# A change to a kernel

A Trainium2 kernel in raw Bass. Each change is traced through the code before it is run; then its result is given, and at the end why.

## The inputs

From the reference program:

~~~python
D_MODEL = 1024
BATCH = 1
SEQ = 256
DEPTH = 2
N_A_LAYERS = DEPTH // 2
N_B_LAYERS = DEPTH - N_A_LAYERS
D_FF = 4 * D_MODEL
NORM_EPS = 1e-6
CHUNK = 128
SGU_WIDTH = D_MODEL
SGU_GROUPS = 8
SGU_GROUP_DIM = SGU_WIDTH // SGU_GROUPS
N_HEADS = 16
N_KV_HEADS = 4
HEADS_PER_GROUP = N_HEADS // N_KV_HEADS
HEAD_DIM = D_MODEL // N_HEADS
CMP_BLOCK = 32
CMP_STRIDE = 16
CMP_HIDDEN = 4 * HEAD_DIM
SEL_BLOCK = 64
N_SELECT = 16
WINDOW = 512
Q_BLOCK = 16
N_BRANCH = 3
FORCE_SCORE = 1e4
DEPTH_2 = 1
GRID_W = 64
CTX_LEN = 256
D_MIX = D_MODEL
GLA_WIDTH = D_MIX // 2
GLA_HEADS = 4
GLA_DV = GLA_WIDTH // GLA_HEADS
GLA_DK = GLA_DV // 2
GLA_QK = GLA_HEADS * GLA_DK
GLA_LOWRANK = 16
GLA_TAU = 16.0
GLA_CHUNK = 64
SC_WIDTH = D_MIX - GLA_WIDTH
D_FF_2 = 2816
EPS = 1e-6
COL_K = 0
COL_V = COL_K + GLA_QK
COL_AF = COL_V + GLA_WIDTH
COL_AB = COL_AF + GLA_LOWRANK
COL_Q = COL_AB + GLA_LOWRANK
COL_OG = COL_Q + GLA_QK
COL_SB = COL_OG + GLA_WIDTH
COL_SC = COL_SB + SC_WIDTH
def setup_inputs(seed=0):
    out = dict(first_inputs(seed))
    for name, value in second_inputs(seed + 1).items():
        if name != "x":
            out[name + "_2"] = value
    return out
def setup_inputs(seed=0):
    import zlib
    import numpy as np
    out = dict(_drawn_inputs(seed))
    spreads = {}
    factors = {'a_ln_b': 3.484,
     'cmp_b1': 5.343,
     'cmp_b2': 3.077,
     'ctx_2': 3.372,
     'b_ada_2': 4.681,
     'g_post_mix_2': 3.356,
     'g_post_ffn_2': 3.361,
     'b_af_2': 5.338,
     'b_ab_2': 5.387,
     'g_head_2': 8.0,
     'b_sc_2': 32.502,
     'b_cf_2': 8.0}
    for name, (base, spread) in spreads.items():
        noise = np.random.default_rng([zlib.crc32(name.encode()), seed]).standard_normal(out[name].shape)
        drawn = base * np.exp(spread * noise) if base else spread * noise
        out[name] = jnp.asarray(drawn.astype(out[name].dtype))
    for name, factor in factors.items():
        out[name] = (out[name] * factor).astype(out[name].dtype)
    return out
~~~

## The kernel

This version passes the check below. Parts that the changes do not touch are left out, as marked.

~~~python
import concourse.bass as bass
from concourse import mybir
F32 = mybir.dt.float32
F32R = mybir.dt.float32r
BF16 = mybir.dt.bfloat16
I8 = mybir.dt.int8
ALU = mybir.AluOpType
ACT = mybir.ActivationFunctionType
AX = mybir.AxisListType
P = 128
T = 256
D = 1024
KT = D // P
EPS = 1e-6
NEG = -1e30
CH = 2048
# ... lines 17 to 26 left out
        self.src, self.kind, self.order = [], [], []
        self.nm, self.na, self.ab, self.um = [], [], [], []
        self.width = []
        self.bank = []
        self.turn = 0
    def restart(self):
        self.turn = 0
    def m(self, src, mids=1, width=CH):
# ... lines 35 to 50 left out
    def last_use(self, bank, before=None):
        n = len(self.bank) if before is None else before
        return max([v + 1 for v in range(n) if self.bank[v] == bank], default=0)
def cols(w, c0, n=256):
    return w.rearrange("(k p) n -> p k n", p=P)[:, :, c0:c0 + n]
def rows(w, r0, n=2):
    return w.rearrange("(k p) n -> p k n", p=P)[:, r0:r0 + n, :]
def build(nc, I, out, upto="ffn2"):
# ... lines 59 to 63 left out
    BATCH = [(0, 0), (0, 2048), (0, 3072), (1, 0), (0, 5120), ("kv", 0), (1, 2048), (1, 3072), (1, 5120),
             (2, 0), (2, 2048), (2, 3072), (2, 5120)]
    S0, G0A, S0B, S1, G0B, SKV, G1A, S1B, G1B, S2, G2A, S2B, G2B = range(13)
    CTX = 13
# ... lines 68 to 74 stand in the diff
        return sum(CHUNKS[v] for v in range(b + 1) if on_pe(v) == on_pe(b))
    def sums_before(b):
        return sum(not on_pe(v) for v in range(b))
    def ada_load():
        a = len(pl.na)
        b = max(v for v in range(13) if FIRST[v] <= a)
        w, c0 = BATCH[b]
# ... lines 82 to 87 left out
    def ada_loads(n):
        for _ in range(n):
            ada_load()
    ada_loads(8)
# ... lines 92 to 98 stand in the diff
                M_U.append(pl.m(cols(I["a_w_in"][0], 256 * (j - 4))))
# ... lines 100 to 107 stand in the diff
        pl.restart()
# ... lines 109 to 118 left out
    if has("attn"):
        pl.restart()
# ... lines 121 to 134 stand in the diff
    if has("gla"):
# ... lines 136 to 177 left out
    hh, hl = hcat[:, :, 0, :], hcat[:, :, 1, :]
# ... lines 179 to 188 left out
    ident = sb("ident", [P, P])
    onesm = sb("onesm", [P, P])
    one1 = sb("one1", [P, 256])
# ... lines 192 to 197 stand in the diff
    coef = sb("coef", [P, 14, KT])
# ... lines 199 to 227 left out
    wT = r("wT", [P, 8, P])
# ... lines 229 to 236 left out
    v_tm = rK("v_tm", [P, 2, D])
    u_fm = rK("u_fm", [P, KT, T])
    vrow = sb("vrow", [P, 6, P], F32, oS + 16384)
# ... lines 240 to 244 left out
    NC, NCP, HD, NG, NH = 15, 16, 64, 4, 16
# ... lines 246 to 269 left out
    qT = sb("qT", [P, KT, T], F32, oK)
    pp = [sb("pp_even", [P, 2, 768], F32, oK + 8192), sb("pp_odd", [P, 2, 768], F32, oS + 16384)]
    bsh = [sb(f"bsh{j}", [P, NG, T], F32, oS + 8192 + 4096 * j) for j in range(2)]
    pts = sb("pts", [P, 2, 1024], F32, oS + 8192)
# ... lines 274 to 326 left out
    ps = [banks[:, 512 * i:512 * i + 512] for i in range(8)]
    sems = {}
    def sem(name):
        if name not in sems:
            sems[name] = nc.alloc_semaphore(name)
        return sems[name]
# ... lines 333 to 345 left out
    BIAS = [C_ADAB + {0: 0, 1: 48, "kv": 96, 2: 112}[w] + c0 // P for w, c0 in BATCH]
    (A_N0, G_N1, A_N2, G_N3, A_KV, A_N4, G_N5, A_N6, G_N7, A_N8, A_N9, G_N10, A_N11, G_N12) = range(14)
    COEFS = {S0: (A_N0, C_NORM[0][0]), G0A: (G_N1, C_NORM[0][1]), S0B: (A_N2, C_NORM[0][2]), G0B: (G_N3, C_NORM[0][3]),
             S1: (A_N4, C_NORM[1][0]), SKV: (A_KV, C_KVN), G1A: (G_N5, C_NORM[1][1]), S1B: (A_N6, C_NORM[1][2]),
# ... lines 350 to 356 stand in the diff
    s_yb, s_sqy, s_tmp, s_x = sem("y_bank_complete"), sem("y_squares"), sem("y_scaled"), sem("x_ready")
    s_sqx, s_xn, s_xT = sem("x_squares"), sem("x_normed"), sem("x_transposed")
    s_t, s_hh, s_h = sem("modulated"), sem("h_hi_ready"), sem("h_ready")
# ... lines 360 to 362 left out
    s_wsT, s_wTc, s_wT = sem("ws_transposed"), sem("ws_copied"), sem("ws_masked")
    s_mix, s_oa = sem("mixed"), sem("gmlp_out_split")
# ... lines 365 to 369 left out
    s_blk, s_hid, s_w2, s_kv = sem("cmp_blocks_split"), sem("cmp_hidden"), sem("cmp_second"), sem("keys_values_ready")
# ... lines 371 to 378 stand in the diff
    s_ctx, s_sqc, s_cn, s_cT = sem("ctx_loaded"), sem("ctx_squares"), sem("ctx_normed"), sem("ctx_transposed")
# ... lines 380 to 392 left out
    U_GMLP, U_FF0, U_ATT, U_FF1, U_GLA, U_FF2 = range(6)
    N_UPD = [0, 1, 2, 3, 4, 5, 6][stage_n]
    GAIN_BANKS = {U_GMLP: (4, 5), U_FF0: (4, 4), U_ATT: (4, 5), U_FF1: (4, 4), U_GLA: (4, 5), U_FF2: (7, 5)}
    NPAIR = NH // 2
# ... lines 397 to 399 left out
    def score_psum(hp, qt, br):
        c0 = [P * qt, (NCP + P) * qt + NCP][br == 0]
# ... lines 402 to 404 left out
    def o_psum(qt, h, br):
        c0 = (3 * (h % 2) + br) * HD1
# ... lines 407 to 422 left out
    with block:
# ... lines 424 to 427 left out
        def _(sp):
# ... lines 429 to 442 left out
            for row, src in ((0, v8(I["c"][0])), (8, v8(I["c_2"][0])), (16, v8(I["c_ctx_2"])),
                             (24, I["norm_g"].rearrange("l i (r p) -> (l i r) p", p=P)), (88, v8(I["kv_norm_g"]))):
                sp.dma_start(vrow[row:row + src.shape[0], 0, :], src).then_inc(s_crow, 16)
            for n in range(NN):
                if n == 2:
                    sp.dma_start(x[:, :, :], x_rows).then_inc(s_x0, 16)
                if n == pl.nm[M_V[3]]:
                    sp.dma_start(ws[:, :, :], I["a_w_s"][0].rearrange("g t s -> t g s")).then_inc(s_gm, 16)
                    sp.dma_start(bs_b[:, :, :], I["a_b_s"][0:1].broadcast_to([P, 8, P])).then_inc(s_gm, 16)
                    sp.dma_start(lng[:, :], I["a_ln_g"][0:1].broadcast_to([P, D])).then_inc(s_gm, 16)
                    sp.dma_start(lnb[:, :], I["a_ln_b"][0:1].broadcast_to([P, D])).then_inc(s_gm, 16)
                load(n)
            for tt in range(2):
                if N_UPD:
                    sp.wait_ge(s_x, 4 * (N_UPD - 1) + 2 * tt + 2)
                else:
                    sp.wait_ge(s_x0, 16)
# ... lines 460 to 462 left out
        def _(act):
            chain = [0]
            def link(ins):
                ins.then_inc(a_ch, 1)
                chain[0] += 1
# ... lines 468 to 474 stand in the diff
# ... lines 475 to 490 left out
            def hi(m):
# ... lines 492 to 495 left out
                act.activation(whi[:, m % SPL, 0:w], raw[:, pl.nm[m] % RAW, 0:w], ACT.Copy).then_inc(s_hi, 1)
            def splits(upto_m):
                while split_next[0] < min(upto_m, NM):
                    hi(split_next[0])
                    split_next[0] += 1
            def ada_row(b):
                ada_rows_ready(act, b)
                if b:
                    act.wait_ge(s_col, b)
                act.activation(stage[:, :], ps[ADA_BANK][:, :], ACT.Copy).then_inc(s_row, 1)
            def gain_row(u, half):
# ... lines 507 to 509 left out
                act.activation(gain[:, 512 * half:512 * half + 512], ps[GAIN_BANKS[u][half]][:, :], ACT.Copy).then_inc(s_gain, 1)
# ... lines 511 to 544 left out
            def modulate(o, c, shift, transposed, banks=X_BANKS):
                act.wait_ge(s_mod, (S2 if shift == CTX else shift) + 1)
                for kt in range(KT):
                    if kt % 2 == 0:
                        act.wait_ge(transposed[0], transposed[1] + kt // 2 + 1)
                    if o:
                        act.wait_ge(s_h, 8 * (o - 1) + kt + 1)
# ... lines 552 to 559 left out
            if has("gmlp"):
# ... lines 561 to 566 left out
                for j in range(4):
                    m = M_U[j]
# ... lines 569 to 580 stand in the diff
                splits(M_AO[3] + 3)
                ada_row(S0B)
                y_squares(U_GMLP, M_AO[3])
            def ffn(f, u):
                m0, c0 = M_FF[f], 16 * f
                u0 = pl.um[m0]
                def epi(c):
                    m = m0 + (2 * c - 1 if c else 0)
                    act.wait_ge(s_mm, m + 1)
                    if c0 + c > 0:
                        act.wait_ge(s_fh, c0 + c)
                        act.wait_ge(s_fsq, c0 + c)
                    act.activation(fr[:, :], ps[pl.bank[u0 + c]][:, :], ACT.Relu).then_inc(s_mid, 1)
                    act.wait_ge(s_mid, u0 + c + 1)
                    if c0 + c > 0:
                        act.wait_ge(s_fact, c0 + c)
# ... lines 597 to 617 left out
            if has("attn"):
# ... lines 619 to 630 left out
                def evac(m, dst, view):
                    act.wait_ge(s_mm, m + 1)
                    act.activation(dst, view(mid_of(m)), ACT.Copy).then_inc(s_mid, 1)
                two = lambda b: b[:, :].rearrange("p (k t) -> p k t", k=2)
                act.wait_ge(s_h, 32)
# ... lines 636 to 652 left out
                evac(M_VS, v_s[:, :, :, 0:HD], vals)
# ... lines 654 to 670 stand in the diff
                                act.activation(hid[:, j, nt, :], ps[2 + j][:, WIN * nt:WIN * nt + WIN], ACT.Gelu_apprx_tanh,
                                               bias=vec[:, C_B1 + 2 * j + nt:C_B1 + 2 * j + nt + 1]).then_inc(s_hid, 1)
                act.wait_ge(s_mm, M_GT + 1)
# ... lines 674 to 676 left out
                def exps(h):
                    p, hp = h // 2, h % 2
                    if hp == 0:
                        act.wait_ge(s_cx, p + 1)
                        c_ = pcm[:, p % 2, :, :, 0:NCP]
                        act.activation(c_, c_, ACT.Exp, scale=HD ** -0.5)
                    act.wait_ge(s_nb, h + 1)
                    for qt in range(2):
                        for br in range(2):
                            c = 2 * qt + br
# ... lines 687 to 726 stand in the diff
                y_squares(U_ATT, M_BO[3])
# ... lines 728 to 734 left out
            if has("gla"):
# ... lines 736 to 744 left out
                two = lambda b: b[:, :].rearrange("p (k t) -> p k t", k=2)
# ... lines 746 to 845 left out
        def _(dve):
# ... lines 847 to 888 left out
            def splits(upto_m):
                while split_next[0] < min(upto_m, NM):
                    n = next_load[0]
                    if pl.kind[n] == "M":
                        lo(pl.order[n])
                        split_next[0] += 1
                    elif not on_pe(pl.ab[pl.order[n]]):
                        mac(pl.order[n])
                    next_load[0] += 1
# ... lines 898 to 939 left out
            def split_h(o, dh, dl):
                def low(kt):
                    dve.wait_ge(s_hh, 8 * o + kt + 1)
                    dve.tensor_tensor(dl[:, kt, :], t32[:, kt, :], dh[:, kt, :], ALU.subtract).then_inc(s_h, 1)
# ... lines 944 to 949 left out
            def gain_diag(u, c):
                if u:
                    dve.wait_ge(s_x, 4 * u)
                d_ = tmp[:, :, :].rearrange("p a (k n) -> p (a k) n", n=P)
                dve.tensor_tensor(d_, ident[:, :].rearrange("p (a n) -> p a n", a=1).broadcast_to([P, KT, P]),
                                  coef[:, c, :].rearrange("p (k a) -> p k a", a=1).broadcast_to([P, KT, P]), ALU.mult).then_inc(s_diag, 1)
# ... lines 956 to 961 left out
            def mods(b):
                dve.wait_ge(s_col, b + 1)
                n = 8 if b in GATES else 16
                grid = lambda a: a.rearrange("p (g n) -> p g n", n=4)
                bias = grid(vec[:, BIAS[b]:BIAS[b] + n])
                if b == S2:
                    dve.tensor_tensor(grid(mod[:, CTX, 0:n]), ada_sums(b, 1), bias, ALU.add)
                dve.tensor_tensor(grid(mod[:, b, 0:n]), ada_sums(b), bias, ALU.add).then_inc(s_read, 1)
                dve.wait_ge(s_read, b + 1)
                if b == S2:
# ... lines 972 to 980 stand in the diff
            dve.tensor_copy(sel4[:, :].rearrange("p (g c) -> p g c", c=2), marks[:, :, 0:2])
            dve.tensor_tensor(sel2[:, :], marks[:, 0:2, 0], marks[:, 2:4, 0], ALU.add).then_inc(s_sel, 1)
# ... lines 983 to 985 left out
# ... lines 986 to 998 stand in the diff
                    if j == 3:
                        for b in range(2):
                            dve.wait_ge(s_wsT, b + 1)
                            dve.tensor_copy(wT[:, 4 * b:4 * b + 4, :], ps[b][:, :].rearrange("p (g t) -> p g t", g=4)).then_inc(s_wTc, 1)
                    if j == 4:
                        dve.wait_ge(s_mid, pl.um[M_V[3]] + 1)
                        dve.wait_ge(s_gm, 64)
                        for tt in range(2):
                            for f in range(2):
                                link(dve.bn_stats(bst[:, tt, f, :], v_tm[:, tt, 512 * f:512 * f + 512]))
                        link(dve.bn_aggr(mv[:, 0, :], bst[:, 0, :, :]))
# ... lines 1010 to 1015 stand in the diff
                link(dve.scalar_tensor_tensor(out=lr[:, 2, :], in0=lr[:, 3, :], scalar=1.5, in1=lr[:, 1, :], op0=ALU.add, op1=ALU.mult))
                for tt in range(2):
                    link(dve.tensor_scalar(v_tm[:, tt, :], v_tm[:, tt, :], mv[:, tt, 0:1], lr[:, 2, tt:tt + 1], ALU.subtract, ALU.mult))
# ... lines 1019 to 1026 stand in the diff
                for b in range(4):
                    dve.wait_ge(s_mix, b + 1)
# ... lines 1029 to 1035 stand in the diff
                dve.wait_ge(s_oa, 4)
                splits(M_AO[3] + 3)
                update_x(U_GMLP)
            def ffn(f, u, gain_of):
                m0, c0 = M_FF[f], 16 * f
                mid0 = pl.um[m0]
                def epi(c):
# ... lines 1043 to 1046 left out
                    dve.wait_ge(s_fh, c0 + c + 1)
                    dve.wait_ge(s_fsq, c0 + c + 1)
                    dve.tensor_tensor(flo[:, c % 3, :], fm[:, :], fhi[:, c % 3, :], ALU.subtract).then_inc(s_fact, 1)
# ... lines 1050 to 1057 stand in the diff
                        link(dve.scalar_tensor_tensor(out=sv[:, 1, :], in0=ssc[:, :, 1], scalar=0.25 / D, in1=sv[:, 1, :],
# ... lines 1059 to 1071 left out
            if has("ffn0"):
# ... lines 1073 to 1075 left out
                splits(M_FF[0] + 3)
# ... lines 1077 to 1083 stand in the diff
                splits(M_VW + 1)
                def compress(j):
# ... lines 1086 to 1089 left out
                    for half in range(2):
                        src = bsh[j][:, :, 16 * half:16 * half + 240].rearrange("p g (c i two) -> p i g c two", c=NC, two=2)[:, :, :, :, 0]
# ... lines 1092 to 1096 left out
                    dve.tensor_copy(bw[j][:, 32 * WIN:32 * WIN + P - WIN], one1[:, 0:P - WIN])
# ... lines 1098 to 1107 stand in the diff
                dve.tensor_scalar(kc[:, :, 0:NC], ps[0][:, 0:60].rearrange("p (g c) -> p g c", g=NG), b2k[:, 0:1], None, ALU.add)\
                   .then_inc(s_kv, 1)
                bias = b2v[0:64, :].rearrange("p (a n) -> p a n", a=1).broadcast_to([64, NG, HD])
# ... lines 1111 to 1114 left out
                dve.wait_ge(s_mid, pl.um[M_GT] + 1)
# ... lines 1116 to 1122 left out
                def scores_out(h):
                    p, hp = h // 2, h % 2
                    if hp == 0:
                        dve.wait_ge(s_S, p + 1)
                        if p >= 2:
                            dve.wait_ge(s_T, 2 * p - 2)
                        c_ = pcm[:, p % 2, :, :, 0:NCP]
                        for i in range(2):
                            ins = dve.tensor_tensor(c_[:, i, :, :], cmp_psum[:, i, :, :], cmm[:, :, :], ALU.add)
                        link(ins)
                        c4 = pcm[:, p % 2, :, :, :].rearrange("p h t n -> p (h t) n")[:, :, 0:NCP]
                        link(dve.tensor_reduce(cmx[:, :], c4, AX.X, ALU.max))
                        m4 = cmx[:, :].rearrange("p (n a) -> p n a", a=1).broadcast_to([P, 4, NCP])
                        dve.tensor_tensor(c4, c4, m4, ALU.subtract).then_inc(s_cx, 1)
                    for qt in range(2):
                        for br in range(2):
                            c = 2 * qt + br
                            ins = dve.tensor_tensor_reduce(pp[p % 2][:, hp, part(qt, br)], score_psum(hp, qt, br),
                                                           cmask[:, P * (1 - qt):T], 1.0, -3e38, ALU.add, ALU.max,
                                                           mx[:, p % 2, hp, c:c + 1])
# ... lines 1143 to 1156 stand in the diff
                    link(dve.tensor_tensor(cf[:, :, :], rec[:, :, :], gate[:, :, 6 * p:6 * p + 6], ALU.mult))
                    om6 = om[:, :, :, :, :].rearrange("p t h b d -> p t (h b) d")
                    for qt in range(2):
# ... lines 1160 to 1165 stand in the diff
                    link(dve.tensor_tensor(flat(osum), om4[:, :, 0, :], om4[:, :, 1, :], ALU.add))
                    if p >= 2:
                        dve.wait_ge(s_oT, p - 1)
                    dve.tensor_tensor(flat(o_tm[:, p % 2, :, :, :]), flat(osum), om4[:, :, 2, :], ALU.add).then_inc(s_osum, 1)
                def low(p):
                    dve.wait_ge(s_oev, p + 1)
# ... lines 1172 to 1191 stand in the diff
                gain_diag(U_ATT, G_N5)
# ... lines 1193 to 1199 left out
            if has("gla"):
# ... lines 1201 to 1236 left out
                row = lambda a, k: a[:, k, :].rearrange("p (r w) -> p r w", w=64)
# ... lines 1238 to 1249 left out
                def fill(n):
                    dve.wait_ge(s_lev, n + 1)
                    for par in range(2):
                        src = ps[2 * (n % 2) + par][:, :].rearrange("p (c i) -> p c i", i=P)
# ... lines 1254 to 1341 left out
        def _(pe):
            def ada_bank_free(b):
                if b:
                    pe.wait_ge(s_read, b)
            def ada_chunk(a):
                b = pl.ab[a]
                i, c = a - FIRST[b], 0 if b < S2 else 1
                full(pe, pl.na[a])
                if i == 0:
                    ada_bank_free(b)
                for g in range(4):
                    w = raw[:, pl.na[a] % RAW, 512 * g:512 * g + 512]
                    k = 2 * i + g // 2 if b in GATES else i
                    mm = pe.matmul(ps[ADA_BANK][32 * g:32 * g + 32, :], cpad[:, c, k, :], w, start=i == 0, stop=i == CHUNKS[b] - 1)
                mm.then_inc(s_ada, 1)
            chunks = [0]
            def ada_chunks(n):
                for a in range(chunks[0], chunks[0] + n):
                    if on_pe(pl.ab[a]):
                        ada_chunk(a)
                chunks[0] += n
            def ada_sum(b):
                if not on_pe(b):
                    pe.wait_ge(s_mac, engine_count(b))
                    ada_bank_free(b)
                    for g in range(2 if b in GATES else 4):
                        mm = pe.matmul(ps[ADA_BANK][32 * g:32 * g + 32, :], one32[:, :], acc[b in GATES][:, 512 * g:512 * g + 512],
                                       start=True, stop=True)
                    mm.then_inc(s_sum, 1)
            def ada_cols(b):
                pe.wait_ge(s_row, b + 1)
                sel, w = (sel4[:, :], 8) if b not in GATES else (sel2[:, :] if on_pe(b) else sel4[:, 0:4:2], 2)
                for n in range(4):
                    mm = pe.matmul(ps[ADA_BANK][:, w * n:w * n + w], stage[:, P * n:P * n + P], sel, start=True, stop=True)
                mm.then_inc(s_col, 1)
# ... lines 1377 to 1448 left out
            def linear_mid(m, ah, al, tm=False, o=None):
                u = pl.um[m]
                split_ready(m)
                mid_free(u)
                bank = ps[pl.bank[u]]
                if o is not None:
                    mm = first_product(m, bank, ah, al, o, tm)
                elif tm:
                    mm = token_major(m, bank, ah, al)
                else:
                    mm = feature_major(m, bank, ah, al)
                mm.then_inc(s_mm, 1)
# ... lines 1461 to 1487 left out
            def ffn(f, o, u):
                m0, c0 = M_FF[f], 16 * f
# ... lines 1490 to 1492 left out
                def ff_out(c):
                    m = m0 + (2 * c + 2 if c < 15 else 31)
                    pe.wait_ge(s_fact, c0 + c + 1)
# ... lines 1496 to 1501 left out
# ... lines 1502 to 1509 stand in the diff
                    if c == 15:
# ... lines 1511 to 1571 stand in the diff
                ffn(0, 1, U_FF0)
            if has("attn"):
# ... lines 1574 to 1576 left out
                for m, t in ((M_VC, 2), (M_KS, 4)):
                    pe.wait_ge(s_t, 8 * 3 + t)
                    linear_mid(m, gh, gl)
# ... lines 1580 to 1585 stand in the diff
                        m = M_CW[j][c]
                        split_ready(m)
                        wh, wl = w_of(m)
                        for i in range(8):
# ... lines 1590 to 1592 left out
# ... lines 1593 to 1609 stand in the diff
                    pe.matmul(ps[0][:, 0:60], w2k[:, nt, :], hid[:, 0, nt, :], start=nt == 0, stop=nt == 1)
                for g in range(NG):
                    for nt in range(2):
                        for i in range(2):
# ... lines 1614 to 1621 stand in the diff
                pe.wait_ge(s_kcp, 128)
                pe.wait_ge(s_mid, pl.um[M_Q[3]] + 1)
# ... lines 1624 to 1639 left out
                def turn_back(p, qt, dst):
                    return pe.transpose(dst, o_tm[:, p % 2, qt, :, :].rearrange("p h d -> p (h d)"), ident[:, :])
# ... lines 1642 to 1652 stand in the diff
                        if hp:
                            mm.then_inc(s_oT, 1)
                    for br in range(2):
                        for qt in range(2):
                            at_ = part(qt, br).start
                            for kt in range(qt + 1):
                                c0 = kt * T + (qt - kt) * P
                                mm = pe.transpose(ps[4 + br][:, c0:c0 + P], pp[p % 2][:, hp, at_ + P * kt:at_ + P * kt + P], ident[:, :])
                        if br == 0:
                            pe.transpose(ps[4][0:64, 384:512], pcm[:, p % 2, hp, :, :].rearrange("p t n -> p (t n)"), ident[:, :])
# ... lines 1663 to 1675 stand in the diff
                        pe.matmul(o_psum(1, h, 1 + br), w[:, P:T], v[:, 0, g, :], start=True, stop=False)
                        pe.matmul(o_psum(1, h, 1 + br), w[:, T:T + P], v[:, 1, g, :], start=False, stop=True)
                    for qt in range(2):
                        k = slice(32 * qt, 32 * qt + NC)
                        mm = pe.matmul(o_psum(qt, h, 0), pts[k, hp, 384:512], vcs[k, g, :], start=True, stop=True)
                    mm.then_inc(s_O, 1)
                chunks[0] = FIRST[G1B]
                scores(0)
                ada_cols(S1B)
                pe.wait_ge(s_gt, 1)
# ... lines 1686 to 1694 stand in the diff
# ... lines 1695 to 1704 left out
                for j in range(4):
                    if j == 1:
                        last_pair(NPAIR - 1)
                    pe.wait_ge(s_oh, 2 * j + 2)
# ... lines 1709 to 1711 left out
                    rows_onto_y(M_BO[j], *h_rows(2 * j), last=j == 3).then_inc(s_mm, 1)
# ... lines 1713 to 1952 left out
~~~

## The check

Each version is built for the chip and then run in the instruction-level simulator with its race detector on. The run must end, and the outputs must be finite and agree with the reference within bounds. A version can fail by a data race, a semaphore race, a deadlock, NaN or inf, wrong values, a read of memory that it has not written, or a refusal by the build. The simulator fills memory that was never written with NaN and refuses most reads of bytes that still belong to an earlier tile.

## Change 1, to the kernel above

~~~diff
--- before.py
+++ after.py
@@ -68,7 +68,7 @@
     GATES = (G0A, G0B, G1A, G1B, G2A, G2B)
     CHUNKS = [4 if b in GATES else 8 for b in range(13)]
     FIRST = [sum(CHUNKS[:b]) for b in range(14)]
-    PE_BATCHES = (S0, S2, G2B)
+    PE_BATCHES = (S0, G0A, S0B, S2, G2B)
     def on_pe(b):
         return b in PE_BATCHES
     def engine_count(b):
@@ -92,7 +92,7 @@
     if has("gmlp"):
         M_V, M_U, M_AO = [], [], []
         for j in range(12):
-            ada_loads([0, 0, 1, 1, 1, 1, 2, 2, 2, 2, 0, 0][j])
+            ada_loads([0, 0, 1, 1, 1, 1, 0, 0, 4, 2, 2, 0][j])
             if j < 4:
                 M_V.append(pl.m(cols(I["a_w_in"][0], 1024 + 256 * j)))
             elif j < 8:
@@ -100,8 +100,8 @@
             else:
                 M_AO.append(pl.m(rows(I["a_w_out"][0], 2 * (j - 8)), 0))
     M_FF = {}
-    FF_ADA = {0: [2, 1, 1, 2, 1, 1, 2, 1, 1, 2, 1, 1, 2, 1, 1, 0], 1: [2, 2, 2, 1, 2, 1, 2, 2, 2, 2, 1, 2, 1, 2, 0, 0]}
-    FF_ENDS = {0: {6: S1, 9: G0B, 14: SKV}, 1: {1: G1B, 6: S2, 9: G2A, 14: S2B}}
+    FF_ADA = {0: [2, 2, 1, 2, 1, 2, 1, 2, 1, 2, 1, 2, 1, 2, 2, 0], 1: [2, 2, 2, 1, 2, 1, 2, 2, 2, 2, 1, 2, 1, 2, 0, 0]}
+    FF_ENDS = {0: {4: S1, 7: G0B, 12: SKV, 14: G1A}, 1: {1: G1B, 6: S2, 9: G2A, 14: S2B}}
     def ends_at(f, c):
         return FF_ENDS[f].get(c)
     def ffn_loads(f):
@@ -121,14 +121,14 @@
         kv_cols = lambda j: cols(I["kv_w"], 256 * j)
         M_KC, M_VC, M_KS = [pl.m(kv_cols(j)) for j in (0, 1, 2)]
         late = []
-        for src, mids, width in ([(kv_cols(j), 1, CH) for j in (4, 3, 5)] +
-                                 [(rows(I["cmp_w1"][j], 8 * c, 8), 0, CH) for j in range(2) for c in range(2)] +
-                                 [(cols(I["b_w_in"][0], 256 * c), 1, CH) for c in range(4)] +
-                                 [(cols(I["b_w_in"][0], 1024, 48), 1, 384)]):
-            ada_loads(1)
+        q_cols = [(cols(I["b_w_in"][0], 256 * c), 1, CH) for c in range(4)]
+        for n, (src, mids, width) in enumerate([(kv_cols(j), 1, CH) for j in (4, 3, 5)] + q_cols[0:1] +
+                                               [(rows(I["cmp_w1"][j], 8 * c, 8), 0, CH) for j in range(2) for c in range(2)] +
+                                               q_cols[1:4] + [(cols(I["b_w_in"][0], 1024, 48), 1, 384)]):
+            ada_loads(1 if n < 4 or n >= 8 else 0)
             late.append(pl.m(src, mids, width))
         M_KW, M_VS, M_VW = late[:3]
-        M_CW, M_Q, M_GT = [late[3:5], late[5:7]], late[7:11], late[11]
+        M_Q, M_CW, M_GT = [late[3], *late[8:11]], [late[4:6], late[6:8]], late[11]
         M_BO = [pl.m(rows(I["b_w_out"][0], 2 * j), 0) for j in range(4)]
     if has("ffn1"):
         ffn_loads(1)
@@ -192,6 +192,7 @@
     eps = sb("eps", [P, 1])
     zb = sb("zb", [P, 512], BF16)
     NV = [96, 107, 99, 99, 112, 48]
+    V_ORDER = (0, 4, 1, 2, 3, 5)
     V0 = [sum(NV[:i]) for i in range(7)]
     vec = sb("vec", [P, V0[6]])
     mod = sb("mod", [P, 14, 16])
@@ -350,7 +351,7 @@
              G1B: (G_N7, C_NORM[1][3]), S2: (A_N8, C_PREMIX), CTX: (A_N9, C_PREMIX), G2A: (G_N10, C_POSTMIX),
              S2B: (A_N11, C_PREFFN), G2B: (G_N12, C_POSTFFN)}
     s_crow = sem("conditions_loaded")
-    s_vrow, s_x0, s_gm = sem("vec_rows_loaded"), sem("x_loaded"), sem("gmlp_rows_loaded")
+    s_vbias, s_vrow, s_x0, s_gm = sem("modulation_bias_rows_loaded"), sem("vec_rows_loaded"), sem("x_loaded"), sem("gmlp_rows_loaded")
     s_const, s_cpad0 = sem("constants_ready"), sem("cpad_zeroed")
     s_vT, s_vec = sem("vec_transposed"), sem("vec_ready")
     s_sg, s_cp, s_sel = sem("c_silu"), sem("c_padded"), sem("row_selector_ready")
@@ -371,8 +372,7 @@
     s_gt = sem("gates_ready")
     s_S, s_Sev, s_cx, s_nb, s_exp = (sem("scores"), sem("scores_evacuated"), sem("cmp_scores_shifted"), sem("max_ready"),
                                      sem("exp_done"))
-    s_T, s_Tev, s_TevD, s_O = (sem("probs_transposed"), sem("probs_copied_by_scalar"), sem("probs_copied_by_vector"),
-                               sem("heads_done"))
+    s_T, s_Tev, s_O = sem("probs_transposed"), sem("probs_copied"), sem("heads_done")
     s_om, s_osum, s_oT, s_oev, s_oh = (sem("heads_scaled"), sem("branches_summed"), sem("pairs_transposed"),
                                        sem("pairs_evacuated"), sem("pairs_split"))
     s_pcm, s_one = sem("cmp_weights_zeroed"), sem("ones_beside_values")
@@ -468,7 +468,7 @@
                 act.wait_ge(a_ch, chain[0])
             def load_rows(tile, row, src):
                 n = src.shape[0]
-                act.dma_start(vrow[row:row + n, tile, :], src).then_inc(s_vrow, 16)
+                act.dma_start(vrow[row:row + n, tile, :], src).then_inc(s_vbias if tile == 4 else s_vrow, 16)
             act.wait_ge(s_vec, 1)
             act.activation(csil[:, :], vec[:, 0:24], ACT.Silu).then_inc(s_sg, 1)
             load_rows(4, 0, I["ada_b"].rearrange("l (r p) -> (l r) p", p=P))
@@ -569,12 +569,13 @@
                     act.wait_ge(s_mm, m + 1)
                     act.activation(u_fm[:, 2 * j:2 * j + 2, :], ps[pl.bank[pl.um[m]]][:, :].rearrange("p (k t) -> p k t", t=T),
                                    ACT.Gelu_apprx_tanh).then_inc(s_mid, 1)
-                    splits(m + 4)
+                    splits(min(m + 4, M_AO[0] + 1))
                     if j == 0:
                         act.wait_ge(s_lv, 1)
                         act.activation(lr[:, 1, :], lr[:, 0, :], ACT.Sqrt).then_inc(s_lr, 1)
-                    if j == 2:
+                    if j == 1:
                         ada_row(G0A)
+                splits(M_AO[3] + 1)
                 use_roots()
                 gain_row(U_GMLP, 0)
                 gain_row(U_GMLP, 1)
@@ -654,17 +655,16 @@
                 splits(M_VS + 4)
                 evac(M_VW, v_w[:, :, :, 0:HD], vals)
                 splits(M_VW + 4)
+                evac(M_Q[0], qT[:, 0:2, :], two)
                 splits(M_CW[1][0] + 1)
                 for j in range(2):
                     act.wait_ge(s_mm, M_CW[j][1] + 1)
                     act.activation(ht[:, j, :], ps[j][0:WIN, 0:T], ACT.Copy).then_inc(s_ht, 1)
-                    if j == 0:
-                        ada_row(G1A)
-                    splits(M_CW[j][1] + 4)
-                for c in range(4):
+                    splits(M_CW[j][1] + 3)
+                for c in range(1, 4):
                     evac(M_Q[c], qT[:, 2 * c:2 * c + 2, :], two)
-                    splits(min(M_Q[c] + 4, M_GT + 3))
-                    if c == 0:
+                    splits(min(M_Q[c] + 3, M_GT + 1))
+                    if c == 1:
                         for j in range(2):
                             act.wait_ge(s_htT, j + 1)
                             for nt in range(2):
@@ -687,40 +687,38 @@
                             p_ = pp[p % 2][:, hp, part(qt, br)]
                             ins = act.activation(p_, p_, ACT.Exp, bias=nb[:, p % 2, hp, c:c + 1], scale=HD ** -0.5)
                     ins.then_inc(s_exp, 1)
-                def copy_even(p):
-                    act.wait_ge(s_T, 2 * p + 1)
-                    if p:
-                        act.wait_ge(s_O, 2 * p - 1)
-                    act.activation(pts[:, 0, 0:512], ps[4][:, :], ACT.Copy).then_inc(s_Tev, 1)
-                def copy_odd(p):
-                    act.wait_ge(s_T, 2 * p + 2)
-                    if p:
-                        act.wait_ge(s_O, 2 * p)
-                    act.activation(pts[:, 1, 0:512], ps[4][:, :], ACT.Copy).then_inc(s_Tev, 1)
+                def copy_head(h):
+                    p, hp = h // 2, h % 2
+                    act.wait_ge(s_T, h + 1)
+                    if h >= 2:
+                        act.wait_ge(s_O, h - 1)
+                    act.activation(pts[:, hp, 0:512], ps[4][:, :], ACT.Copy).then_inc(s_Tev, 1)
                     if p >= 3:
                         act.wait_ge(s_oh, p - 2)
                     n = 512 if p >= 2 else 384
-                    act.activation(pts[:, 1, 512:512 + n], ps[5][:, 0:n], ACT.Copy).then_inc(s_Tev, 1)
+                    act.activation(pts[:, hp, 512:512 + n], ps[5][:, 0:n], ACT.Copy).then_inc(s_Tev, 1)
                 def high(p):
                     act.wait_ge(s_oT, p + 1)
                     if p < NPAIR - 2:
-                        act.wait_ge(s_TevD, p + 3)
-                        act.wait_ge(s_Tev, 3 * p + 9)
+                        act.wait_ge(s_Tev, 4 * p + 12)
                     act.activation(hh[:, p, :].rearrange("p (t n) -> p t n", t=2), turned(p), ACT.Copy).then_inc(s_oev, 1)
                 exps(0)
+                exps(1)
                 for p in range(NPAIR):
-                    copy_even(p)
-                    exps(2 * p + 1)
+                    copy_head(2 * p)
                     if p + 1 < NPAIR:
                         exps(2 * p + 2)
-                    copy_odd(p)
+                    copy_head(2 * p + 1)
                     if p >= 2:
                         high(p - 2)
+                    if p + 1 < NPAIR:
+                        exps(2 * p + 3)
                     if p >= 5:
                         splits(M_BO[0] + p - 4)
                 high(NPAIR - 2)
                 use_roots()
                 high(NPAIR - 1)
+                splits(M_BO[3] + 1)
                 gain_row(U_ATT, 0)
                 gain_row(U_ATT, 1)
                 splits(M_BO[3] + 3)
@@ -972,9 +970,10 @@
                     coefs(CTX)
                 coefs(b).then_inc(s_mod, 1)
                 dve.wait_ge(s_mod, b + 1)
-            def vectors(i):
-                dve.wait_ge(s_vT, i + 1)
-                dve.tensor_copy(vec[:, V0[i]:V0[i + 1]], ps[2 + i % 2][:, 0:NV[i]]).then_inc(s_vec, 1)
+            def vectors(n):
+                i = V_ORDER[n]
+                dve.wait_ge(s_vT, n + 1)
+                dve.tensor_copy(vec[:, V0[i]:V0[i + 1]], ps[2 + n % 2][:, 0:NV[i]]).then_inc(s_vec, 1)
             vectors(0)
             dve.wait_ge(s_const, 5)
             marks = ident[:, :].rearrange("p (g r) -> p g r", r=32)
@@ -986,13 +985,15 @@
             dve.tensor_copy(cpad[:, 1, :, 0], csil[:, 8:16]).then_inc(s_cp, 1)
             dve.tensor_copy(cpad[:, 1, :, 1], csil[:, 16:24]).then_inc(s_cp, 1)
             norm_x(0)
-            for i in range(1, 6):
-                vectors(i)
-            dve.wait_ge(s_vec, 6)
+            vectors(1)
+            dve.wait_ge(s_vec, 2)
             splits(1)
             mods(S0)
             split_h(0, hh, hl)
             splits(3)
+            for n in range(2, 6):
+                vectors(n)
+            dve.wait_ge(s_vec, 6)
             if has("gmlp"):
                 for j in range(8):
                     splits(min(j + 4, 8))
@@ -1010,6 +1011,8 @@
                         link(dve.bn_aggr(mv[:, 1, :], bst[:, 1, :, :]))
                         link(dve.tensor_scalar(lr[:, 2, :], mv[:, :, 1], EPS, None, ALU.add))
                         dve.reciprocal(lr[:, 0, :], lr[:, 2, :]).then_inc(s_lv, 1)
+                mods(G0A)
+                gain_diag(U_GMLP, G_N1)
                 dve.wait_ge(s_lr, 1)
                 link(dve.tensor_tensor(lr[:, 3, :], lr[:, 1, :], lr[:, 1, :], ALU.mult))
                 link(dve.scalar_tensor_tensor(out=lr[:, 3, :], in0=lr[:, 3, :], scalar=-0.5, in1=lr[:, 2, :], op0=ALU.mult, op1=ALU.mult))
@@ -1019,8 +1022,7 @@
                 for tt in range(2):
                     link(dve.tensor_tensor(v_tm[:, tt, :], v_tm[:, tt, :], lng[:, :], ALU.mult))
                     dve.tensor_tensor(v_tm[:, tt, :], v_tm[:, tt, :], lnb[:, :], ALU.add).then_inc(s_vn, 1)
-                mods(G0A)
-                gain_diag(U_GMLP, G_N1)
+                splits(M_AO[0] + 1)
                 dve.wait_ge(s_h, 8)
                 dve.wait_ge(s_mid, pl.um[M_U[3]] + 1)
                 dve.wait_ge(s_mm, M_U[3] + 1)
@@ -1029,7 +1031,7 @@
                     bias = bs_b[:, 2 * b:2 * b + 2, :].rearrange("p g (a t) -> p g a t", a=1).broadcast_to([P, 2, 2, P])
                     q = slice(2 * b, 2 * b + 2)
                     link(dve.tensor_tensor(t32[:, q, :].rearrange("p g (a t) -> p g a t", a=2),
-                                           ps[4 + b][:, :].rearrange("p (g a t) -> p g a t", g=2, a=2), bias, ALU.add))
+                                           ps[4 + b % 3][:, :].rearrange("p (g a t) -> p g a t", g=2, a=2), bias, ALU.add))
                     link(dve.tensor_tensor(h32[:, q, :], t32[:, q, :], u_fm[:, q, :], ALU.mult))
                     link(dve.tensor_copy(hh[:, q, :], h32[:, q, :]))
                     dve.tensor_tensor(hl[:, q, :], h32[:, q, :], hh[:, q, :], ALU.subtract).then_inc(s_oa, 1)
@@ -1050,8 +1052,8 @@
                 for c in range(16):
                     epi(c)
                     splits(m0 + 2 * c + 4)
-                    if ends_at(f, c - 1) is not None and c < 15:
-                        mods(ends_at(f, c - 1))
+                    if ends_at(f, c - 2) is not None:
+                        mods(ends_at(f, c - 2))
                     if c == 5 and f == 1 and has("gla"):
                         dve.wait_ge(s_sqc, 4)
                         link(dve.tensor_scalar(sv[:, 1, :], ssc[:, :, 0], 0.25 / D, 0.25 * EPS, ALU.mult, ALU.add))
@@ -1077,7 +1079,7 @@
                 ffn(0, U_FF0, G_N3)
             if has("attn"):
                 norm_x(2)
-                mods(SKV)
+                mods(G1A)
                 split_h(2, gh, gl)
                 splits(M_KC + 3)
                 split_h(3, hh, hl)
@@ -1098,10 +1100,9 @@
                     dve.tensor_tensor(low, b60, high, ALU.subtract).then_inc(s_blk, 1)
                     dve.wait_ge(s_blk, j + 1)
                 compress(0)
-                splits(M_CW[0][1] + 1)
+                splits(M_Q[0] + 1)
                 compress(1)
-                splits(M_Q[1] + 1)
-                mods(G1A)
+                splits(M_Q[3] + 1)
                 dve.wait_ge(s_aw, 96)
                 dve.wait_ge(s_w2, 1)
                 link(dve.memset(kc[:, :, NC:NCP], 0.0))
@@ -1143,14 +1144,6 @@
                     ins.then_inc(s_Sev, 1)
                     dve.wait_ge(s_Sev, h + 1)
                     dve.tensor_scalar(nb[:, p % 2, hp, :], mx[:, p % 2, hp, :], -HD ** -0.5, None, ALU.mult).then_inc(s_nb, 1)
-                def copy_even(p):
-                    dve.wait_ge(s_T, 2 * p + 1)
-                    if p:
-                        dve.wait_ge(s_O, 2 * p - 1)
-                    if p >= 3:
-                        dve.wait_ge(s_oh, p - 2)
-                    n = 512 if p >= 2 else 384
-                    dve.tensor_copy(pts[:, 0, 512:512 + n], ps[5][:, 0:n]).then_inc(s_TevD, 1)
                 def gated(p):
                     dve.wait_ge(s_O, 2 * p + 2)
                     link(dve.reciprocal(rec[:, :, :], o_all[:, :, :, HD]))
@@ -1160,6 +1153,7 @@
                         c_ = cf[:, qt, :].rearrange("p (n a) -> p n a", a=1).broadcast_to([P, 6, HD])
                         ins = dve.tensor_tensor(om6[:, qt, :, :], o_all[:, qt, :, 0:HD], c_, ALU.mult)
                     ins.then_inc(s_om, 1)
+                def branches(p):
                     dve.wait_ge(s_om, p + 1)
                     om4 = om[:, :, :, :, :].rearrange("p t h b d -> p (t h) b d")
                     flat = lambda a: a[:, :, :, :].rearrange("p t h d -> p (t h) d")
@@ -1172,20 +1166,24 @@
                     r_ = lambda a: a[:, p, :].rearrange("p (t n) -> p t n", t=2)
                     dve.tensor_tensor(r_(hl), turned(p), r_(hh), ALU.subtract).then_inc(s_oh, 1)
                 scores_out(0)
+                scores_out(1)
                 mods(S1B)
                 dve.wait_ge(s_gt, 1)
                 for p in range(NPAIR):
-                    scores_out(2 * p + 1)
-                    copy_even(p)
                     if p + 1 < NPAIR:
                         scores_out(2 * p + 2)
                     if p:
                         gated(p - 1)
+                    if p + 1 < NPAIR:
+                        scores_out(2 * p + 3)
+                    if p:
+                        branches(p - 1)
                     if p >= 2:
                         low(p - 2)
                     if p >= 5:
                         splits(M_BO[0] + p - 4)
                 gated(NPAIR - 1)
+                branches(NPAIR - 1)
                 low(NPAIR - 2)
                 low(NPAIR - 1)
                 dve.wait_ge(s_oh, 8)
@@ -1502,8 +1500,8 @@
                 for c in range(16):
                     if c < 15:
                         ff_in(c + 1)
-                    if ends_at(f, c - 1) is not None and c < 15:
-                        ada_cols(ends_at(f, c - 1))
+                    if ends_at(f, c - 1) is not None:
+                        ada_sum(ends_at(f, c - 1))
                     if c == 14:
                         pe.wait_ge(s_mid, u0 + 14)
                         gain_row(u, 0)
@@ -1511,61 +1509,71 @@
                         gain_row(u, 1)
                     ff_out(c)
                     ada_chunks(FF_ADA[f][c])
-                    if ends_at(f, c) is not None:
-                        ada_sum(ends_at(f, c))
-                ada_cols(ends_at(f, 14))
-            def vectors(i):
-                if i >= 2:
-                    pe.wait_ge(s_vec, i - 1)
-                pe.transpose(ps[2 + i % 2][:, 0:NV[i]], vrow[0:NV[i], i, :], ident[0:NV[i], 0:NV[i]]).then_inc(s_vT, 1)
+                    if ends_at(f, c - 1) is not None:
+                        ada_cols(ends_at(f, c - 1))
+            def vectors(n):
+                i = V_ORDER[n]
+                if n >= 2:
+                    pe.wait_ge(s_vec, n - 1)
+                pe.transpose(ps[2 + n % 2][:, 0:NV[i]], vrow[0:NV[i], i, :], ident[0:NV[i], 0:NV[i]]).then_inc(s_vT, 1)
             pe.wait_ge(s_const, 5)
             pe.wait_ge(s_crow, 16 * 5)
             vectors(0)
             pe.wait_ge(s_cp, 3)
             pe.wait_ge(s_sel, 1)
             pe.wait_ge(s_cpad0, 2)
-            for a in range(3):
-                ada_chunk(a)
-            pe.wait_ge(s_vrow, 16 * 15)
-            for i in range(1, 6):
-                vectors(i)
+            ada_chunks(5)
             x_transposes(0)
-            for a in range(3, 8):
-                ada_chunk(a)
-            chunks[0] = 8
+            ada_chunks(2)
+            pe.wait_ge(s_vbias, 16 * 2)
+            vectors(1)
+            ada_chunks(1)
             ada_cols(S0)
             if has("gmlp"):
                 for j in range(4):
+                    if j >= 2:
+                        ada_chunks(1)
                     linear_mid(M_V[j], hh, hl, tm=True, o=0 if j == 0 else None)
+                    if j == 0:
+                        pe.wait_ge(s_vrow, 16 * 13)
+                        for n in range(2, 6):
+                            vectors(n)
                 pe.wait_ge(s_gm, 64)
                 for b in range(2):
                     for q in range(4):
                         mm = pe.transpose(ps[b][:, q * P:q * P + P], ws[:, 4 * b + q, :], ident[:, :])
                     mm.then_inc(s_wsT, 1)
                 for j in range(4):
+                    if j < 2:
+                        ada_chunks(1)
                     linear_mid(M_U[j], hh, hl)
                     if j == 2:
-                        ada_sum(G0A)
-                ada_cols(G0A)
+                        ada_cols(G0A)
+                def mix(b):
+                    for g in (2 * b, 2 * b + 1):
+                        for tt in range(2):
+                            c0 = (g % 2) * T + tt * P
+                            mm = pe.matmul(ps[4 + b % 3][:, c0:c0 + P], v_tm[:, tt, g * P:g * P + P], wT[:, g, :], start=True, stop=True)
+                    mm.then_inc(s_mix, 1)
+                ada_chunks(2)
                 pe.wait_ge(s_wT, 1)
                 pe.wait_ge(s_vn, 2)
                 pe.wait_ge(s_mid, pl.um[M_U[3]] + 1)
-                ada_bank_free(G0A + 1)
-                for b in range(4):
-                    for g in (2 * b, 2 * b + 1):
-                        for tt in range(2):
-                            c0 = (g % 2) * T + tt * P
-                            mm = pe.matmul(ps[4 + b][:, c0:c0 + P], v_tm[:, tt, g * P:g * P + P], wT[:, g, :], start=True, stop=True)
-                    mm.then_inc(s_mix, 1)
-                pe.wait_ge(s_vec, 6)
+                for b in range(3):
+                    mix(b)
+                pe.wait_ge(s_wTc, 2)
                 open_y()
+                ada_chunks(2)
                 for j in range(4):
                     pe.wait_ge(s_oa, j + 1)
+                    if j == 0:
+                        mix(3)
                     if j == 3:
                         gain_row(U_GMLP, 0)
                         gain_row(U_GMLP, 1)
-                        ada_sum(S0B)
                     rows_onto_y(M_AO[j], *h_rows(2 * j), last=j == 3).then_inc(s_mm, 1)
+                    if j < 2:
+                        ada_chunks(2)
                 ada_cols(S0B)
                 chunks[0] = FIRST[S1]
             if has("ffn0"):
@@ -1580,6 +1588,8 @@
                 linear_mid(M_KW, gh, gl)
                 for m in (M_VS, M_VW):
                     linear_mid(m, gh, gl, tm=True)
+                pe.wait_ge(s_h, 8 * 4)
+                linear_mid(M_Q[0], hh, hl)
                 for j in range(2):
                     pe.wait_ge(s_blk, j + 1)
                     for c in range(2):
@@ -1593,17 +1603,13 @@
                             pe.matmul(ps[j][:, 0:T], ah, wl[:, i, :], start=False, stop=False)
                             mm = pe.matmul(ps[j][:, 0:T], al, wh[:, i, :], start=False, stop=c == 1 and i == 7)
                         mm.then_inc(s_mm, 1)
-                    if j == 0:
-                        ada_sum(G1A)
-                pe.wait_ge(s_h, 8 * 4)
-                linear_mid(M_Q[0], hh, hl)
+                linear_mid(M_Q[1], hh, hl)
                 for j in range(2):
                     pe.wait_ge(s_ht, j + 1)
                     for nt in range(2):
                         mm = pe.transpose(ps[2 + j][:, WIN * nt:WIN * nt + WIN], ht[:, j, P * nt:P * nt + P], ident[0:WIN, 0:WIN])
                     mm.then_inc(s_htT, 1)
-                ada_cols(G1A)
-                linear_mid(M_Q[1], hh, hl)
+                linear_mid(M_Q[2], hh, hl)
                 pe.wait_ge(s_hid, 4)
                 pe.wait_ge(s_aw, 96)
                 for nt in range(2):
@@ -1614,8 +1620,7 @@
                             mm = pe.matmul(ps[1][32 * i:32 * i + NC, HD * g:HD * g + HD], hid[:, 1, nt, NC * g:NC * g + NC], w2v[:, nt, :],
                                            start=nt == 0, stop=nt == 1)
                 mm.then_inc(s_w2, 1)
-                for j in (2, 3):
-                    linear_mid(M_Q[j], hh, hl)
+                linear_mid(M_Q[3], hh, hl)
                 linear_mid(M_GT, hh, hl, tm=True)
                 ada_sum(S1B)
                 pe.wait_ge(s_kv, 2)
@@ -1642,11 +1647,8 @@
                 def turn(h):
                     p, hp = h // 2, h % 2
                     pe.wait_ge(s_exp, h + 1)
-                    if hp:
-                        pe.wait_ge(s_Tev, 3 * p + 1)
-                        pe.wait_ge(s_TevD, p + 1)
-                    elif p:
-                        pe.wait_ge(s_Tev, 3 * p)
+                    if h:
+                        pe.wait_ge(s_Tev, 2 * h)
                     if p >= 2:
                         pe.wait_ge(s_osum, p - 1)
                         mm = turn_back(p - 2, hp, ps[5][:, 384:512])
@@ -1663,13 +1665,9 @@
                     mm.then_inc(s_T, 1)
                 def values(h):
                     p, hp, g = h // 2, h % 2, h // 4
-                    if hp:
-                        pe.wait_ge(s_Tev, 3 * p + 3)
-                    else:
-                        if p:
-                            pe.wait_ge(s_om, p)
-                        pe.wait_ge(s_Tev, 3 * p + 1)
-                        pe.wait_ge(s_TevD, p + 1)
+                    pe.wait_ge(s_Tev, 2 * h + 2)
+                    if p and not hp:
+                        pe.wait_ge(s_om, p)
                     for br, v in ((0, v_s), (1, v_w)):
                         w = pts[:, hp, 512 * br:512 * br + 384]
                         pe.matmul(o_psum(0, h, 1 + br), w[:, 0:P], v[:, 0, g, :], start=True, stop=True)
@@ -1686,9 +1684,9 @@
                 ada_bank_free(S1B + 1)
                 pe.wait_ge(s_one, 3)
                 for p in range(NPAIR):
-                    turn(2 * p)
                     if p + 1 < NPAIR:
                         scores(p + 1)
+                    turn(2 * p)
                     if p:
                         values(2 * p - 1)
                     turn(2 * p + 1)
~~~

### Trace

1. The hunks, in order.
- `PE_BATCHES` gains G0A and S0B, which now accumulate straight into ADA_BANK.
- The gmlp load schedule changes, as do `FF_ADA[0]` and `FF_ENDS[0]`. `FF_ADA[1]` and `FF_ENDS[1]` keep their values.
- Attention loads: M_Q[0] moves ahead of M_CW, with 8 ada loads in place of 12.
- `V_ORDER` reorders the vector-row transposes and copies, and `s_vbias` splits the vector-row loads. `s_TevD` is removed.
- ScalarE: ada_row(G0A) moves to j == 1, Q[0] is evacuated early, `copy_head` replaces two helpers, and `high` has a new threshold.
- VectorE: vectors(2..5) come later, mods(G0A) moves, mix reads banks 4 + b % 3, ffn mods use `c - 2`, the attention copies are gone, and `gated`/`branches` are split.
- TensorE: in `ffn`, ada_sum and ada_cols move around ada_chunks. The gmlp chunks interleave, mix(3) is delayed, Q order, `turn` and `values` waits and scores order change.

2. Chunk arithmetic. `CHUNKS` in batch order is 8,4,8,8,4,8,4,8,4,8,4,8,4. So `FIRST` is 0,8,12,20,28,32,40,44,52,56,64,68,76,80. In gmlp, 8 + (1+1+1+1+4+2+2) = 20 = FIRST[S1]. `FF_ADA[0]` sums to 24, reaching 44 = FIRST[S1B]. Attention loads one each for n = 0..3 and 8..11, 8 in all, reaching 52 = FIRST[G1B]. The counts agree, and `chunks[0] = FIRST[G1B]` matches.

3. FF_ENDS[0] against cumulative chunks from 20: 22, 24, 25, 27, 28 at c = 4 (S1 complete at 28). Then 30, 31, 33 at c = 7 (G0B complete at 32), 34, 36, 37, 39, 40 at c = 12 (SKV), 42, 44 at c = 14 (G1A). Each end is reached when named. The last, `ends_at(0, 14)`, has its sum and cols at c = 15, and VectorE does `mods(G1A)` after `norm_x(2)`. Order of s_col stays S1, G0B, SKV, G1A.

4. gmlp with G0A on TensorE. Does the first G0A chunk wait on something later? Chunk 8 is issued before M_V[2] and needs s_read >= 1. `ada_cols(S0)` was issued before the loop and VectorE's `mods(S0)` precedes `split_h(0...)`, so it is met. Chunks 9, 10, 11 go before M_V[3], M_U[0], M_U[1]. ScalarE's `ada_row(G0A)` comes at j == 1 and `ada_cols(G0A)` after M_U[2]. S0B's chunk 12 in `ada_chunks(2)` needs s_read >= 2. `mods(G0A)` now stands on VectorE ahead of `dve.wait_ge(s_lr, 1)`, and cols(G0A) was already issued. No cycle there.

5. S0B's 8 chunks: 2 + 2 before the AO loop, 2 after AO[0], 2 after AO[1], then `ada_cols(S0B)`. Complete. The select for an on-PE gate is `sel2[:, :] if on_pe(b)`, which fits G0A.

6. mix(3) uses bank 4 + 3 % 3 = 4, which mix(0) used. It is issued after `pe.wait_ge(s_oa, 1)`, and that increment is on VectorE's last op of b = 0, chained after the read of bank 4. Gain rows into banks 4 and 5 follow s_oa >= 4. Closed by those waits.

7. Vector rows. Position n uses bank 2 + n % 2 on both engines, and both take i from V_ORDER, so the tiles match. Position 1 is tile 4, loaded under s_vbias. The two loads behind 16 * 2 are partly left out, but the old 15 splits into 13 + 2, and tile 4's 112 rows match 96 plus 16 kv rows. TensorE's n = 4 waits s_vec >= 3, given by VectorE's vectors(2) after `splits(3)`. Nothing printed makes that depend on a later TensorE instruction.

8. The ffn loop on TensorE. New order per c: ff_in(c+1); ada_sum(ends_at(c-1)); ff_out(c); ada_chunks(FF_ADA[f][c]); ada_cols(ends_at(c-1)). The cols now stand after the chunks; before, they stood ahead of ff_out. Can a chunk need what those cols produce? `ada_chunk` with i == 0 calls `ada_bank_free(b)`, meaning `pe.wait_ge(s_read, b)`, but only for batches on TensorE.

9. f = 0: the chunks are 20..43, batches S1, G0B, SKV, G1A. None is in PE_BATCHES, so `ada_chunks` issues nothing. At c = 5, sum(S1) and cols(S1) are adjacent in effect. mods(S1) comes at c = 6 and sum(G0B) at c = 8 waits s_read >= 4, given by mods(S1). Fine.

10. f = 1, by hand. Start at chunks[0] = 52. c = 0 takes 52, 53; c = 1 takes 54, 55: all G1B, not on TensorE. `FF_ENDS[1]` has 1: G1B. At c = 2: `ada_sum(G1B)` waits the VectorE macs and s_read >= 8 (mods(S1B), done in attention), then writes ADA_BANK. ff_out(2). Then `ada_chunks(FF_ADA[1][2])` = 2 chunks, 56 and 57. FIRST[S2] = 56, so chunk 56 has b = S2 = 9, `on_pe(9)` true, i = 0. It executes `pe.wait_ge(s_read, 9)`.

11. Who raises s_read to 9? `mods(b)` raises it once each, and its own `dve.wait_ge(s_read, b + 1)` shows value b + 1. So 9 comes from mods(G1B), b = 8. mods(G1B) starts with `dve.wait_ge(s_col, 9)`. The ninth s_col increment is in `ada_cols(G1B)`, the statement after `ada_chunks` at c = 2. TensorE is waiting in front of it; the Trainium skill's TensorE page allows only LDWEIGHTS to be pulled ahead while matmuls keep program order, so the cols cannot overtake.

12. Could the lines left out save it? The printed `ada_chunk` and `ada_bank_free` are whole, and the loop that issues them is shown. The old order issued cols(G1B) at c = 2 before the chunks, which is why it ran. The cycle is TensorE on s_read 9, VectorE on s_col 9, s_col on TensorE.

13. Attention, briefly. `copy_head` gives 2 increments of s_Tev per head. `values(h)` waits 2h + 2 and `turn(h)` waits 2h, which agree. `high(p)` waits 4p + 12, meaning heads 0..2p+5; ScalarE calls high(p-2) after copy_head(2p+1), giving 4p + 4 = 4(p-2) + 12. Met. scores(p+1) ahead of turn(2p) depends on a score-bank wait that is left out. VectorE's scores_out(2p+2) overwrites pp[(p+1) % 2] after s_S >= p + 2, and for p + 1 >= 2 also `s_T` >= 2(p+1) - 2 = 2p, which covers turns up to head 2p - 1, the old users of that buffer.

14. Weighing. No fault appeared in the printed gmlp, ffn0 or attention lines. The wait in ffn1 at c = 2 is a certain cycle on every schedule: the first S2 chunk needs the bank freed by mods(G1B), whose columns TensorE issues only afterwards. The forecast is a deadlock.

Verdict before the run: it deadlocks (chance of passing: 3 in 100).

### Result

The version deadlocked.

~~~text
DeadlockException: Deadlock detected!
simulate(): machine quiescent with 54 timeline(s) still parked — deadlock:
  core 0 I-11794: parked on SemWait { wait: SyncWait { sync_type: semaphore, id: 108, ant_name: Some("chunk_multiplied"), wait_mode: sem_ge_imm, wait_value: Some(95), wait_reg: None }, receive_overhead_ns: 35 }
  core 0 I-1514: parked on SemWait { wait: SyncWait { sync_type: semaphore, id: 108, ant_name: Some("chunk_multiplied"), wait_mode: sem_ge_imm, wait_value: Some(71), wait_reg: None }, receive_overhead_ns: 4 }
  core 0 I-3417: parked on SemWait { wait: SyncWait { sync_type: semaphore, id: 113, ant_name: Some("ada_columns_ready"), wait_mode: sem_ge_imm, wait_value: Some(9), wait_reg: None }, receive_overhead_ns: 7 }
[cut]
~~~

## Trying a fix

Steps 10 and 11 found this: the parked wait for `ada_columns_ready` at 9 is `mods(G1B)`. By recount 63 matrices precede ffn1, so `chunk_multiplied` 71 is `ff_in(4)`, behind blocked chunk 56. The repair puts `ada_cols` ahead of `ada_chunks`; keeping it after `ff_out` preserves the new order.

~~~diff
--- before.py
+++ after.py
@@ -1509,7 +1509,7 @@
                         gain_row(u, 1)
                     ff_out(c)
-                    ada_chunks(FF_ADA[f][c])
                     if ends_at(f, c - 1) is not None:
                         ada_cols(ends_at(f, c - 1))
+                    ada_chunks(FF_ADA[f][c])
             def vectors(n):
                 i = V_ORDER[n]
~~~

The columns of G1B are then issued before chunk 56 waits for `s_read` 9. VectorE reaches `mods(G1B)` at its c = 3; the message shows it parked there already, so its epilogue and splits before that point do not need the chunk. In ffn0 the swap changes nothing, since its chunks issue nothing. The ScalarE row placement is left out, and a later fault in ffn1 or gla may have been hidden; that is the main risk. Chance of passing: 85 in 100.

The patched version passed the check.

The run confirms that the columns had to precede chunk 56, and nothing that the cycle hid shows; the patched version was not run on a chip. The patch cures the cycle. It gives up the chunks' place ahead of the wait for the row copy, which matters only at c = 2 of ffn1, where that place was the deadlock. Directly ahead of `ff_out(c)` may also serve, but at c = 15 that rests on where ScalarE copies the row, which is left out; the old order issued that last batch's columns only after the loop. That `chunk_multiplied` names `s_mm` and `ada_columns_ready` names `s_col` rests on left-out lines.

## Why change 1 failed

The rule is the code's own: an in-order engine cannot pass a wait whose increment depends on its later instruction. Before the change, the columns stood ahead of both `ff_out` and the chunks, which protected these same ffn1 tables. A chip would hang too, since the Trainium skill keeps matmuls in program order.

The trace in hindsight. The forecast was right, and steps 10 and 11 decided it. Step 9 is loose where it calls sum(S1) and cols(S1) adjacent in effect: `ff_out(5)`, with its wait on `s_fact`, stands between them, though this does not change the forecast. Step 7 rested partly on row loads that are left out, and step 13 left the score-bank wait open. The patched version keeps those lines unchanged, so its pass settles both doubts as far as the simulator's check reaches.

To carry over. When a loop's column or sum step is moved past its chunk step, find each new batch whose chunks the same engine issues and whose first chunk falls in or before the trip that issues the previous batch's columns (here c = 2, the trip after G1B's last chunk), and check that its bank-free wait does not depend on the moved step; a table left unchanged for one of two calls needs the same recount.
